# A change to a kernel

A Trainium2 kernel in raw Bass. Each change is traced through the code before it is run; then its result is given, and at the end why.

## The inputs

From the reference program:

~~~python
D_MODEL = 1024
BATCH = 1
SEQ = 512
DEPTH = 1
POOL_WINDOWS = (2, 4, 8, 16)
POOL_GROUPS = len(POOL_WINDOWS)
POOL_GROUP_W = 128
POOL_W = POOL_GROUPS * POOL_GROUP_W
N_HEADS = 8
HEAD_DIM = 64
N_KV_GROUPS = 2
HEADS_PER_GROUP = N_HEADS // N_KV_GROUPS
ATTN_W = N_HEADS * HEAD_DIM
KV_W = N_KV_GROUPS * HEAD_DIM
N_KV_SLOTS = 6
N_NSA_BRANCHES = 3
CMP_BLOCK = 32
CMP_STRIDE = 16
CMP_HIDDEN = 128
SEL_BLOCK = 64
N_SELECT = 16
WINDOW = 512
QUERY_CHUNK = 16
ROPE_THETA = 500000.0
ROT_DIM = HEAD_DIM // 4
N_MERGE = 2
D_FF = 2816
CONV_WIDTH = 3
IN_W = POOL_W + ATTN_W + N_KV_SLOTS * KV_W + N_HEADS * N_NSA_BRANCHES + N_MERGE * D_MODEL
RMS_EPS = 1e-6
NEG_INF = -1e30
SEL_FORCE = 1e9
CHUNK = 64
EPS = 1e-6
GDN_HEADS = 4
GDN_DK = 128
GDN_DV = 128
GDN_CONV = 4
ATT_HEADS = 8
ATT_DH = 64
ATT_BAND = 9
REL_CLIP = 128
FFN_CONV = 3
KEY_A = GDN_HEADS * GDN_DK
VAL_A = GDN_HEADS * GDN_DV
WIDTH_B = ATT_HEADS * ATT_DH
D_IN = sum(IN_SIZES)
CONV_A = 2 * KEY_A + VAL_A
def setup_inputs(seed=0):
    out = dict(first_inputs(seed))
    for name, value in second_inputs(seed + 1).items():
        if name != "x":
            out[name + "_2"] = value
    return out
def setup_inputs(seed=0):
    import zlib
    import numpy as np
    out = dict(_drawn_inputs(seed))
    spreads = {}
    factors = {'q_norm_g': 8.0,
     'k_norm_g': 8.0,
     'cmp_pe': 3.353,
     'conv_b': 8.0,
     'norm_mix_w_2': 6.161,
     'gdn_norm_w_2': 8.0,
     'norm_ffn_w_2': 15.711,
     'conv_ffn_b_2': 16.729,
     'norm_final_w_2': 7.487,
     'rel_bias_2': 4.087}
    for name, (base, spread) in spreads.items():
        noise = np.random.default_rng([zlib.crc32(name.encode()), seed]).standard_normal(out[name].shape)
        drawn = base * np.exp(spread * noise) if base else spread * noise
        out[name] = jnp.asarray(drawn.astype(out[name].dtype))
    for name, factor in factors.items():
        out[name] = (out[name] * factor).astype(out[name].dtype)
    return out
~~~

## The kernel

This version passes the check below. Parts that the changes do not touch are left out, as marked.

~~~python
from contextlib import ExitStack
import numpy as np
import concourse.bass as bass
from concourse import mybir
F32 = mybir.dt.float32
F32R = mybir.dt.float32r
I32 = mybir.dt.int32
ALU = mybir.AluOpType
ACT = mybir.ActivationFunctionType
AXX = mybir.AxisListType.X
P = 128
T = 512
D = 1024
DK = D // P
FF = 2816
FK = FF // P
NT = T // P
NH = 8
DH = 64
GH = 4
CH = 64
NCH = T // CH
NCMP = (T - 32) // 16 + 1
NEG = -1.0e30
EPS = 1e-6
CMP_PIECES = 8
SLOT = 11 * P
STAGES = [
# ... lines 29 to 32 left out
PIECES = 4
def fill_plan(steps):
    plan, total = {}, 0
    for name, n, num, den in steps:
        start = total
        for i in range(n):
            behind = start + num * (i + 1) // den
            plan[name, i] = (total, behind)
            total = behind
    return plan, total
FILL2, FILLED2 = fill_plan([("start", 1, 3, 1), ("norm", 8, 2, 1), ("gates", 2, 3, 1), ("rows", 4, 2, 1), ("ready", 1, 3, 1), ("first", 4, 1, 1),
                            ("level", 20, 9, 10), ("chunk", 8, 3, 2), ("out", 4, 3, 1), ("turn", 4, 2, 1),
                            ("unit", 16, 22, 16)])
FILL1, FILLED1 = fill_plan([("start", 1, 3, 1), ("norm", 6, 2, 1), ("turn", 3, 2, 1), ("compress", 5, 1, 1), ("scores", 2, 4, 1),
                            ("unit", 32, 30, 32)])
assert FILLED1 == PIECES * 2 * DK
assert FILLED2 == PIECES * (12 + 2 * DK)
CONST = {}
# ... lines 51 to 56 left out
N_CONST = _at
PARAM = {}
# ... lines 59 to 64 left out
N_PARAM = _at
# ... lines 66 to 69 left out
    def put(name, value):
        at, n = CONST[name]
        c[:, at:at + n] = value
# ... lines 73 to 107 left out
def lin(a, b, i):
    return a + b * i if isinstance(i, int) else i * b + a
class Chunk:
    def __init__(self, first, half, i, index, loop):
        self.first, self.half, self.i, self.index, self.loop = first, half, i, index, loop
        self.slot = first % 2
    def count(self, more=0):
        return lin(self.first + more, 2 * self.half, self.i)
    def loads(self):
        return lin(16 * (self.first // 2 + 1), 16 * self.half, self.i)
def units(eng, n):
    full = n // 2
    for j in range(2):
        yield 0, j
    if full > 2:
        with eng.Fori(1, full - 1) as i:
            for j in range(2):
                yield i, j
    for u in range(2 * (full - 1), n):
        yield u // 2, u % 2
def chunk_table():
    base, at, sizes = {}, 0, []
    for name, n, per, kt in STAGES:
        base[name] = at
        sizes += [kt] * (n * per)
        at += n * per
    return base, sizes
def two_blocks(nc, t_in, out):
    BASE, SIZES = chunk_table()
    INFO = {name: (n, per, kt) for name, n, per, kt in STAGES}
    NCHUNK = len(SIZES)
    def chunk(name, i, j, q=0):
        n, per, kt = INFO[name]
        local = per * j + q
        return Chunk(BASE[name] + local, per, i, lin(local, 2 * per, i), not isinstance(i, int))
    ctx = ExitStack()
    with ctx:
        kb = 1024
        base = -(-nc.sbuf_base // 512) * 512
        def sb(name, shape, dt, at):
            return nc.alloc_sbuf_tensor_at(name, shape, dt, offset=base + int(at))
        def sem(name):
            return ctx.enter_context(nc.semaphore(name))
        at = 0
# ... lines 152 to 154 left out
        X = sb("X", [P, DK, T], F32, at); at += DK * T * 4
# ... lines 156 to 164 left out
        def area(name, shape, dt, at_kb):
            n = 4 * int(np.prod(shape[1:]))
            assert at_kb * kb + n <= arena_size, (name, at_kb, n, arena_size)
            return sb(name, shape, dt, arena + at_kb * kb)
        def const(name, *shape):
            a, n = CONST[name]
            v = consts[:, a:a + n]
            if len(shape) == 2:
                v = v.rearrange("p (a b) -> p a b", a=shape[0])
            return v
        def param(name, a=0, n=None):
            at, size = PARAM[name]
            return params[:, at + a:at + a + (size - a if n is None else n)]
# ... lines 178 to 186 left out
        KC, VC, VS, VW, KS, KW, GT = range(8, 15)
# ... lines 188 to 240 left out
        state = area("state", [P, 2, GH, P], F32, 88)
# ... lines 242 to 274 left out
        banks = ctx.enter_context(nc.psum_tensor("banks", [P, 8, T], F32))
        ACC, BS, BT, BO = 0, 2, 4, 6
        POOLED = (BS + 1, BT + 1)
        def bank(n, shape=None):
            v = banks[:, n, :]
            return v.rearrange("p (a b) -> p a b", a=shape) if shape else v
        late1 = nc.dram_tensor("late1_scratch", (DK, 2, P, T), F32, kind="Internal").ap()
        late2 = nc.dram_tensor("late2_scratch", (6 + DK, 2, P, T), F32, kind="Internal").ap()
        rel_dram = nc.dram_tensor("rel_scratch", (NH, 640), F32, kind="Internal").ap()
        w_loaded = [sem(f"w_loaded{s}") for s in range(2)]
        hi_ready = sem("hi_ready")
        lo_ready = sem("lo_ready")
# ... lines 287 to 361 left out
        LATE_BANK = (1, 1)
        block = ctx.enter_context(nc.Block())
        WITH_X = 4 * GH
        def corrected(k):
            return 2 * min(k + 1, WITH_X) + max(k + 1 - WITH_X, 0)
        def level(n):
            return const("level", 6, P)[:, n, :].unsqueeze(1).to_broadcast([P, NT, P])
        POOL_STEPS = [5 + gi for gi in range(4)]
        def pooling(eng, gi):
            step = [sum(POOL_STEPS[:gi])]
            def then(ins):
                step[0] += 1
                ins.then_inc(pooled, 1)
                eng.wait_ge(pooled, step[0])
            w, cur, u, d = 2 ** (gi + 1), 0, p1[:, gi, :], 1
            then(eng.tensor_copy(pool_pad[:, 0, 16:], u))
            while d < w:
                then(eng.tensor_tensor(pool_pad[:, 1 - cur, 16:], pool_pad[:, cur, 16:],
                                       pool_pad[:, cur, 16 - d:16 + T - d], ALU.add))
                cur, d = 1 - cur, 2 * d
            s, m = pool_pad[:, cur, :], pool_pad[:, 1 - cur, :]
            then(eng.tensor_scalar(m[:, 32:], s[:, 32:], 1.0 / w, None, ALU.mult))
            then(eng.tensor_tensor(m[:, 16:32], s[:, 16:32], const("count", 4, 16)[:, gi, :], ALU.mult))
            then(eng.tensor_tensor(u, m[:, 16:], u, ALU.subtract))
        def rows(half):
            return slice(half * DH, (half + 1) * DH)
        def ahead(c, q_kt):
            if c.loop:
                return Chunk(c.first + 2, c.half, c.i, None, True), q_kt
            n = c.count() + 2
            return (Chunk(n, 0, 0, None, False), SIZES[n]) if n < NCHUNK else (None, 0)
        def low(eng, c, kt):
            eng.wait_ge(hi_ready, c.count(1))
            eng.tensor_tensor(w_lo[:, c.slot, 0:kt * P], w_raw[:, c.slot, 0:kt * P],
                              w_hi[:, c.slot, 0:kt * P], ALU.subtract).then_inc(lo_ready, 1)
        def next_low(eng, name, i, j, q=0):
            c2, kt2 = ahead(chunk(name, i, j, q), INFO[name][2])
            if c2:
                low(eng, c2, kt2)
        def wait(eng, s, value):
            if not isinstance(value, int) or value > 0:
                eng.wait_ge(s, value)
        @block.sync
        def _(sp):
            def cmp_piece(e):
                sp.dma_start(cmp_w1.rearrange("p c (e n) -> p (c e) n", e=CMP_PIECES // 2)[:, e, :],
                             t_in["cmp_w1"][e]).then_inc(cmp_in, 16)
            def load(c, name, kt):
                wait(sp, lo_ready, c.count(-1))
                sp.dma_start(w_raw[:, c.slot, 0:kt * P], t_in["w_" + name][c.index]).then_inc(w_loaded[c.slot], 16)
            def store_late(b, late, stage, n):
                sp.wait_ge(filled[b], n + 1)
                sp.dma_start(late[n // 2, n % 2], stage[:, n % 2, :]).then_inc(late_stored[b][n % 2], 16)
            def late(name, b, scratch, stage):
                n = INFO[name][0]
                for c in range(n):
                    load(chunk(name, c // 2, c % 2), name, DK)
                    if c >= 3:
                        store_late(b, scratch, stage, c - 3)
            def merge(name, b, last, late_, scratch, stage, first_gate, sg):
                n = INFO[late_][0]
                def gates(m, j):
                    sp.dma_start(sg[:, j, :, :], scratch.rearrange("n a p t -> n p a t")[m + first_gate])\
                        .then_inc(gate_in[b][j], 16)
                for i, j in units(sp, DK):
                    load(chunk(name, i, j), name, DK)
                    m = lin(j, 2, i)
                    if isinstance(m, int) and m == 0:
                        store_late(b, scratch, stage, n - 3)
                        last()
                        for j_ in range(2):
                            for half in range(2):
                                sp.wait_ge(late_stored[b][half], 16 * (first_gate + j_ + 1))
                            gates(j_, j_)
                    elif isinstance(m, int) and m == 1:
                        store_late(b, scratch, stage, n - 2)
                        store_late(b, scratch, stage, n - 1)
                        sp.wait_ge(late_stored[b][0], 16 * ((n + 1) // 2))
                        sp.wait_ge(late_stored[b][1], 16 * (n // 2))
                    else:
                        sp.wait_ge(y_nsa_done[b], m - 1)
                        gates(m, j)
            for name, n, per, kt in STAGES:
                if name == "fill1":
                    late(name, 0, late1, stage1)
                elif name == "mix1":
                    merge(name, 0, lambda: sp.wait_ge(pool_mul, 4), "fill1", late1, stage1, 0, sg1)
                elif name == "in1":
                    for i, j in units(sp, n):
                        if isinstance(i, int) and i == 0:
                            for q in range(2 * j, 2 * j + 2):
                                sp.dma_start(X[:, 2 * q:2 * q + 2, :], t_in["x"][:, 2 * q:2 * q + 2, :])\
                                    .then_inc(x_in[q], 16)
                                if q == 0:
                                    load(chunk(name, i, j), name, kt)
                        if not (isinstance(i, int) and i == 0 and j == 0):
                            load(chunk(name, i, j), name, kt)
                        if isinstance(i, int) and i == 0 and j == 1:
                            sp.dma_start(consts[:, :], t_in["consts"]).then_inc(consts_in, 16)
                        if not isinstance(i, int) and j == 0:
                            cmp_piece(i + -1)
                        elif isinstance(i, int) and i > 0:
                            cmp_piece(CMP_PIECES - n + 2 * i + j)
                elif name == "fill2":
                    late(name, 1, late2, stage2)
                elif name == "mix2":
                    merge(name, 1, lambda: sp.wait_ge(turned[1], 4), "fill2", late2, stage2, 6, sg2)
                else:
                    for i, j in units(sp, n):
                        for q in range(per):
                            load(chunk(name, i, j, q), name, kt)
            for m in range(DK):
                sp.wait_ge(y_done, m + 1)
                sp.dma_start(out[:, m, :], y_out[:, m, :]).then_inc(out_stored, 16)
            sp.wait_ge(out_stored, 16 * DK)
        @block.gpsimd
        def _(pool):
            def lows(name, plan, total):
                state = [0]
                def serve(*at):
                    upto = (plan[at][0] if at else total) // PIECES
                    while state[0] < upto:
                        next_low(pool, name, state[0] // 2, state[0] % 2)
                        state[0] += 1
                return serve
            low(pool, Chunk(0, 0, 0, None, False), DK)
            low(pool, Chunk(1, 0, 0, None, False), DK)
            for i, j in units(pool, INFO["in1"][0]):
                next_low(pool, "in1", i, j)
            pool.wait_ge(copied["in1"], 15)
            pool.wait_ge(consts_in, 16)
            pool.memset(pool_pad[:, :, 0:16], 0.0).then_inc(pad_zero, 1)
            pool.memset(kc_two[:, :, :], 0.0).then_inc(pad_zero, 1)
            pool.memset(vc_nat[:, :, :], 0.0).then_inc(pad_zero, 1)
            pool.wait_ge(pad_zero, 3)
            serve = lows("fill1", FILL1, FILLED1)
            serve("norm", 2)
            pooling(pool, 0)
            serve("norm", 4)
            pooling(pool, 1)
            serve("norm", 5)
            pool.wait_ge(n_sum, 6)
            pool.memset(cmp_blk[:, :, :, :, :], 0.0).then_inc(blk_zero, 1)
            serve("turn", 2)
            serve("compress", 4)
            pool.wait_ge(c_pe, 2)
            pool.memset(pc_t[:, :, :], 0.0).then_inc(blk_zero, 1)
            serve("scores", 0)
            serve("scores", 1)
            serve()
            pool.wait_ge(copied["in2z"], 5)
            pool.wait_ge(lo_ready, BASE["fill2"] + 2)
            pool.memset(gb_rows[:, :], 0.0).then_inc(blk_zero, 1)
            serve = lows("fill2", FILL2, FILLED2)
            for h in range(GH):
                if h < 3:
                    serve("rows", h + 1)
                if h == 2:
                    serve("ready", 0)
                pool.wait_ge(d_dve, 11 * (h + 1) if h < 2 else 11 * GH)
                pool.tensor_tensor(b_t[:, (h + 2) % GH, :, :], a_t[:, h, :, :], level(0), ALU.mult).then_inc(i_mask, 1)
            for k in range(5 * GH):
                pool.wait_ge(i_bx, k + 1)
                pool.wait_ge(i_y, min(k + 1, GH))
                pool.tensor_tensor(b_t[:, (k + 2) % GH, :, :], a_t[:, k % GH, :, :], level(1 + k // GH), ALU.mult)\
                    .then_inc(i_mask, 1)
                serve("first", k) if k < GH else serve("level", k - GH)
            for k in range(4 * GH, 5 * GH):
                serve("level", k)
            for c in range(NCH):
                serve("chunk", c)
            for n in range(4):
                serve("out", n)
            for v in range(4):
                serve("turn", v)
            pool.wait_ge(rel_loaded, 16)
            pool.memset(rel[0:CH, :, 0:CH], NEG).then_inc(blk_zero, 1)
            serve()
        @block.scalar
        def _(act):
            def high(c, kt):
                act.wait_ge(w_loaded[c.slot], c.loads())
                wait(act, chunk_done, c.count(-1))
                act.activation(w_hi[:, c.slot, 0:kt * P], w_raw[:, c.slot, 0:kt * P], ACT.Copy)\
                    .then_inc(hi_ready, 1)
            def next_high(name, i, j, q=0):
                c2, kt2 = ahead(chunk(name, i, j, q), INFO[name][2])
                if c2:
                    high(c2, kt2)
            def plain(name, behind_pair=None):
                for i, j in units(act, INFO[name][0]):
                    next_high(name, i, j)
                    if behind_pair and isinstance(i, int) and i == 0 and j == 1:
                        behind_pair()
            def late(name, plan, total):
                state = [0]
                def serve(*at):
                    upto = (plan[at][0] if at else total) // PIECES
                    while state[0] < upto:
                        next_high(name, state[0] // 2, state[0] % 2)
                        state[0] += 1
                return serve
            def logs_and_exps():
                act.preload_act_table_set("natural_log_exp_and_others")
            def norm(n):
                logs_and_exps()
                act.wait_ge(mean_done, n + 1)
                act.activation(rms_inv[:, :], bank(BS), ACT.Ln, bias=EPS, scale=1.0 / D).then_inc(ln_done, 1)
                act.wait_ge(ln_done, n + 1)
                act.activation(rms_inv[:, :], rms_inv[:, :], ACT.Exp, scale=-0.5).then_inc(inv_done, 1)
            def gained(n, m, j):
                if n < 4:
                    act.activation(h_hi[:, m, :], X[:, m, :], ACT.Copy, scale=gains[:, m + DK * n, :])\
                        .then_inc(hh_done, 1)
                wait(act, sum_done, m + (DK * n - 1))
                act.activation(sq_ring[:, j, :], X[:, m, :], ACT.Square).then_inc(sq_done, 1)
            def residual(name, n):
                for m in range(DK):
                    i, j = m // 2, m % 2
                    for q in range(INFO[name][1]):
                        next_high(name, i, j, q)
                    act.wait_ge(x_done, lin(DK * (n - 1) + j + 1, 2, i))
                    gained(n, lin(j, 2, i), j)
            def merge(name, b, sg, mt, mix_hi):
                for i, j in units(act, DK):
                    m = lin(j, 2, i)
                    act.wait_ge(gate_in[b][j], lin(16, 16, i))
                    act.activation(sg[:, j, :, :], sg[:, j, :, :], ACT.Sigmoid).then_inc(gate_sig[b], 1)
                    next_high(name, i, j)
                    act.wait_ge(mixed[b], lin(j + 1, 2, i))
                    act.activation(mix_hi[:, m, :], mt[:, 2, :], ACT.Copy).then_inc(mix_hh[b], 1)
            def ffn(name, b, steps):
                for i, j in units(act, FK):
                    next_high(name, i, j, 0)
                    act.wait_ge(conv_done[b], lin(steps * j + 4, 2 * steps, i))
                    act.activation(t_gate[:, j, :], t_gate[:, j, :], ACT.Silu).then_inc(silu_done[b], 1)
                    next_high(name, i, j, 1)
                    act.wait_ge(gated[b], lin(j + 1, 2, i))
                    act.activation(act_hi[:, lin(j, 2, i), :], t_gate[:, j, :], ACT.Copy).then_inc(act_hh[b], 1)
            def inverse_roots(tiles, sq, rt, s_sq, s_ms, s_ln, s_inv, s_used, scale, serve=None):
                def square(n):
                    wait(act, s_ms, n - 1)
                    act.activation(sq[:, n % 2, :], tiles[n], ACT.Square).then_inc(s_sq, 1)
# ... lines 605 to 607 left out
                for n in range(len(tiles)):
# ... lines 609 to 614 left out
                    if serve:
                        serve("norm", n)
                    if n + 2 < len(tiles):
                        square(n + 2)
# ... lines 619 to 645 left out
            def fetch(n, first):
                act.dma_start(p2b[:, first:first + 4, :].rearrange("p (n a) t -> p n a t", a=2),
                              late2[first // 2:first // 2 + 2].rearrange("n a p t -> p n a t"))\
                    .then_inc(qkv_in[n], 16)
# ... lines 650 to 659 left out
            def tables():
                act.wait_ge(start_step, 9)
                act.activation(rope[:, 1, :], angle[:, 1, :], ACT.Sin).then_inc(sin_done, 1)
                act.activation(rope[:, 0, :], angle[:, 2, :], ACT.Sin).then_inc(sin_done, 1)
                act.wait_ge(start_step, 11)
                act.dma_start(rel_dram, rel_ext[:, :]).then_inc(rel_stored, 16)
                act.dma_start(cmp_w2[:, :, :], t_in["cmp_w2"]).then_inc(cmp_in, 16)
                act.dma_start(pool_w[:, :, :], t_in["pool_w"]).then_inc(cmp_in, 16)
# ... lines 668 to 751 left out
            for h in range(GH):
# ... lines 753 to 763 left out
                act.activation(gd_last[:, h, :], gam_row[:, CH - 1:T:CH], ACT.Copy).then_inc(d_act, 1)
                serve("rows", h)
            serve("ready", 0)
            for h in range(GH):
                serve("first", h)
            for k in range(5 * GH):
                act.wait_ge(i_bx, GH + k + 1)
                wait(act, i_pe, corrected(k - 2) if k >= 2 else 0)
                act.activation(bx[:, k % 2, :, :], bank(BT + k % 2, NT), ACT.Copy).then_inc(i_cp, 1)
                serve("level", k)
            for h in range(GH):
                act.wait_ge(r_w, 2 * h + 1)
# ... lines 776 to 780 left out
            for p in range(NT):
                serve("chunk", 2 * p)
                serve("chunk", 2 * p + 1)
                act.wait_ge(r_o, 2 * p + 2)
                act.activation(o_nat[:, p, :, :], bank(BO + p % 2, GH), ACT.Copy).then_inc(r_ocp, 1)
# ... lines 786 to 807 left out
            for v in range(4):
                serve("turn", v)
                act.wait_ge(turned[1], v + 1)
                act.activation(v2_nat[:, :, v * P:(v + 1) * P], bank(BO + v % 2, NT), ACT.Copy)\
# ... lines 812 to 814 left out
            merge("mix2", 1, sg2, mt2, mix2_hi)
            residual("out2", 3)
            norm(3)
            ffn("up2", 1, 8)
            residual("down2", 4)
            norm(4)
        @block.vector
        def _(dve):
            def sub(out_, a, b):
                return dve.tensor_tensor(out_, a, b, ALU.subtract)
            def gained(n, m, j, first):
                if n < 4:
                    dve.wait_ge(hh_done, m + (DK * n + 1))
                    dve.scalar_tensor_tensor(h_lo[:, m, :], X[:, m, :], gains[:, m + DK * n, :], h_hi[:, m, :],
                                             ALU.mult, ALU.subtract).then_inc(hl_done, 1)
                dve.wait_ge(sq_done, m + (DK * n + 1))
                if first:
                    dve.tensor_copy(sq_sum[:, :], sq_ring[:, j, :]).then_inc(sum_done, 1)
                else:
                    dve.wait_ge(sum_done, m + DK * n)
                    dve.tensor_tensor(sq_sum[:, :], sq_sum[:, :], sq_ring[:, j, :], ALU.add).then_inc(sum_done, 1)
            def scaled(dst, src):
                return dve.tensor_tensor(dst, src, rms_inv[:, :], ALU.mult)
            def late(name, b, plan, total, stage):
                state = [0]
                def serve(*at):
                    upto = (plan[at][0] if at else total) // PIECES
                    while state[0] < upto:
                        n = state[0]
                        dve.wait_ge(chunk_done, chunk(name, n // 2, n % 2).count(1))
                        wait(dve, late_stored[b][n % 2], 16 * (n // 2))
                        scaled(stage[:, n % 2, :], bank(ACC + (n + LATE_BANK[b]) % 2)).then_inc(filled[b], 1)
                        state[0] += 1
                return serve
            def residual(name, n):
                per = INFO[name][1]
                for i, j in units(dve, DK):
                    m = lin(j, 2, i)
                    for q in range(per - 1):
                        next_low(dve, name, i, j, q)
                    dve.wait_ge(chunk_done, chunk(name, i, j, per - 1).count(1))
                    dve.tensor_tensor(X[:, m, :], X[:, m, :], bank(ACC + j), ALU.add).then_inc(x_done, 1)
                    gained(n, m, j, isinstance(i, int) and m == 0)
                    next_low(dve, name, i, j, per - 1)
            def copy_tiles(name, dst, lows=False):
                for i, j in units(dve, INFO[name][0]):
                    dve.wait_ge(chunk_done, chunk(name, i, j).count(1))
                    scaled(dst[:, lin(j, 2, i), :], bank(ACC + j)).then_inc(copied[name], 1)
                    if lows:
                        next_low(dve, name, i, j)
            def merge(name, b, sg, mt, mix_hi, mix_lo):
                dve.wait_ge(lo_ready, BASE[name] + 2)
                for i, j in units(dve, DK):
                    m = lin(j, 2, i)
                    dve.wait_ge(gate_sig[b], lin(j + 1, 2, i))
                    dve.wait_ge(first_half[b], lin(j + 1, 2, i))
                    wait(dve, mixed[b], m)
                    dve.tensor_tensor(mt[:, 0, :], bank(BS), sg[:, j, 0, :], ALU.mult).then_inc(y_pool_done[b], 1)
                    dve.wait_ge(chunk_done, chunk(name, i, j).count(1))
                    dve.tensor_tensor(mt[:, 1, :], bank(BS + 1), sg[:, j, 1, :], ALU.mult).then_inc(y_nsa_done[b], 1)
                    dve.wait_ge(y_pool_done[b], lin(j + 1, 2, i))
                    dve.wait_ge(y_nsa_done[b], lin(j + 1, 2, i))
                    wait(dve, mix_hl[b], m)
                    dve.tensor_tensor(mt[:, 2, :], mt[:, 0, :], mt[:, 1, :], ALU.add).then_inc(mixed[b], 1)
                    next_low(dve, name, i, j)
                    dve.wait_ge(mix_hh[b], lin(j + 1, 2, i))
                    sub(mix_lo[:, m, :], mt[:, 2, :], mix_hi[:, m, :]).then_inc(mix_hl[b], 1)
            def ffn(name, b, steps):
                prm = param("conv1" if b == 0 else "conv2").rearrange("p (f w) -> p f w", w=4)
                def conv(dst, src, raw, f, done, i, j):
                    def w(k):
                        return prm[:, f, k:k + 1]
                    wait(dve, conv_done[b], lin(done + 4 - steps, 2 * steps, i))
                    scaled(raw, src).then_inc(conv_done[b], 1)
                    dve.wait_ge(conv_done[b], lin(done + 1, 2 * steps, i))
                    wait(dve, act_hl[b], lin(j - 1, 2, i))
# ... lines 891 to 897 left out
                for i, j in units(dve, FK):
                    f = lin(j, 2, i)
                    val = t_val[:, j, :]
                    dve.wait_ge(chunk_done, chunk(name, i, j, 0).count(1))
                    conv(t_gate[:, j, :], bank(ACC), t_raw[:, 0, :], f, steps * j, i, j)
                    next_low(dve, name, i, j, 0)
                    dve.wait_ge(chunk_done, chunk(name, i, j, 1).count(1))
                    if b == 0:
                        wait(dve, gated[b], lin(j - 1, 2, i))
                        scaled(val, bank(ACC + 1)).then_inc(conv_done[b], 1)
                    else:
                        conv(val, bank(ACC + 1), t_raw[:, 1, :], lin(FK + j, 2, i), steps * j + 4, i, j)
                    next_low(dve, name, i, j, 1)
                    dve.wait_ge(conv_done[b], lin(steps * j + steps, 2 * steps, i))
                    dve.wait_ge(silu_done[b], lin(j + 1, 2, i))
# ... lines 913 to 915 left out
            def attention(a, mask, serve, gated_=False):
                n = len(a.pairs)
                for s in range(n + 5):
# ... lines 919 to 954 left out
                    if s < n:
                        serve("unit", s)
                serve()
            step = [0]
            def start(ins):
                step[0] += 1
                ins.then_inc(start_step, 1)
                dve.wait_ge(start_step, step[0])
# ... lines 963 to 965 left out
            TURN = (6.28125, 0.0019350051879882812, 3.019915981956753e-07)
            MAGIC = 12582912.0
# ... lines 968 to 974 left out
            for part in TURN:
                start(dve.scalar_tensor_tensor(ang, turns, -part, ang, ALU.mult, ALU.add))
            start(dve.scalar_tensor_tensor(tmp, ang, -1.0, ang, ALU.mult, ALU.max))
            start(dve.tensor_scalar(tmp, tmp, -1.0, float(np.pi / 2), ALU.mult, ALU.add))
            dve.wait_ge(rel_in, 16)
            start(dve.tensor_scalar(rel_ext[:, 0:256], rel_row[:, 1:257], DH ** 0.5, None, ALU.mult))
            start(dve.tensor_scalar(rel_ext[:, 256:640], rel_row[:, 256:257].to_broadcast([NH, 384]), DH ** 0.5,
                                    None, ALU.mult))
            dve.wait_ge(inv_done, 1)
            copy_tiles("in1", p1)
            tiles = [(t, param("q_gain")) for t in (4, 5, 6, 7)] + [(KS, param("k_gain", 1, 1)),
                                                                   (KW, param("k_gain", 2, 1))]
            dve.wait_ge(sin_done, 2)
            dve.wait_ge(rel_stored, 16)
            def rotate(n):
                x = p1[:, tiles[n][0], :]
                dve.wait_ge(n_gain, n + 1)
                wait(dve, n_sum, n - 1)
                dve.tensor_tensor(nr_c[:, n % 2, :], x, rope[:, 0, :], ALU.mult).then_inc(n_cos, 1)
                dve.wait_ge(n_rot, n + 1)
                dve.tensor_tensor(nr_s[:, n % 2, :], bank(BT + n % 2), rope[:, 1, :], ALU.mult).then_inc(n_sin, 1)
                dve.wait_ge(n_cos, n + 1)
                dve.wait_ge(n_sin, n + 1)
                dve.tensor_tensor(x, nr_c[:, n % 2, :], nr_s[:, n % 2, :], ALU.add).then_inc(n_sum, 1)
            serve = late("fill1", 0, FILL1, FILLED1, stage1)
            for n, (t, gain) in enumerate(tiles):
                dve.wait_ge(n_inv, n + 1)
                dve.scalar_tensor_tensor(p1[:, t, :], p1[:, t, :], gain, nr_r[:, n % 2, :], ALU.mult, ALU.mult)\
                    .then_inc(n_gain, 1)
                if n:
                    rotate(n - 1)
                serve("norm", n)
            rotate(5)
            serve("turn", 0)
            dve.wait_ge(blk_zero, 1)
            pe_ = param("pe").rearrange("p (c l) -> p c l", c=2)
            for c in range(2):
                for g in range(2):
                    src = p1[rows(g), KC + c, :].rearrange("p (a b) -> p b a", b=16)
                    for l2 in range(2):
                        dve.tensor_tensor(cmp_blk[rows(g), c, 16 * l2:16 * l2 + 16, g, :], src[:, :, l2:l2 + NCMP],
                                          pe_[rows(g), c, 16 * l2:16 * l2 + 16].unsqueeze(2).to_broadcast(
                                              [DH, 16, NCMP]), ALU.add).then_inc(blk_done, 1)
            for n in (1, 2):
                serve("turn", n)
            dve.wait_ge(pooled, sum(POOL_STEPS[:2]))
            pooling(dve, 2)
            serve("compress", 0)
            pooling(dve, 3)
            for n in (1, 2):
                serve("compress", n)
            dve.wait_ge(c_act, 8)
            dve.scalar_tensor_tensor(kc_t[:, :], banks[:, BO, 0:NCMP], param("k_gain", 0, 1), kc_tmp[:, 1, :],
                                     ALU.mult, ALU.mult).then_inc(c_dve, 1)
            dve.wait_ge(c_dve, 1)
            dve.tensor_tensor(kc_tmp[:, 2, :], kc_t[:, :], rope[:, 0, 31:T:16], ALU.mult).then_inc(c_dve, 1)
            serve("compress", 3)
            dve.wait_ge(c_pe, 8)
            dve.tensor_tensor(kc_tmp[:, 3, :], banks[:, BT, 0:NCMP], rope[:, 1, 31:T:16], ALU.mult)\
# ... lines 1034 to 1036 left out
            for half in range(2):
                dve.tensor_tensor(kc_two[rows(half), half, :], kc_tmp[rows(half), 2, :], kc_tmp[rows(half), 3, :],
                                  ALU.add).then_inc(c_dve, 1)
            for gi in range(4):
                dve.wait_ge(yp_h, gi + 1)
                dve.scalar_tensor_tensor(yp_lo[:, gi, :], bank(POOLED[gi % 2]), param("pool_scale", gi, 1),
                                         yp_hi[:, gi, :], ALU.mult, ALU.subtract).then_inc(yp_l, 1)
            serve("compress", 4)
            flat = cmp_s[:, :, :, :, :].rearrange("p a b c n -> p (a b c) n")
            wide = [P, 32, NCMP]
# ... lines 1047 to 1058 left out
            sub(flat, flat, cmp_red[:, 0, :].unsqueeze(2).to_broadcast(wide)).then_inc(s_dve, 1)
            serve("scores", 0)
            dve.wait_ge(s_act, 1)
            dve.tensor_reduce(cmp_red[:, 1, :], flat, AXX, ALU.add).then_inc(s_dve, 1)
            serve("scores", 1)
            dve.wait_ge(s_dve, 7)
            dve.reciprocal(cmp_red[:, 2, :], cmp_red[:, 1, :]).then_inc(s_dve, 1)
# ... lines 1066 to 1085 left out
            for i, j in units(dve, 12):
                t = lin(j, 2, i)
                src, raw, dst = bank(ACC + j), cv_raw[:, j, :], cv[:, j, :]
                dve.wait_ge(chunk_done, chunk("in2c", i, j).count(1))
                wait(dve, cv_done, lin(5 * j - 5, 10, i))
                scaled(raw, src).then_inc(cv_done, 1)
# ... lines 1092 to 1094 left out
                for k in range(1, 4):
                    dve.wait_ge(cv_done, lin(5 * j + k + 1, 10, i))
                    dve.scalar_tensor_tensor(dst[:, k:], raw[:, 0:T - k], taps[:, t, 3 - k:4 - k], dst[:, k:],
                                             ALU.mult, ALU.add).then_inc(cv_done, 1)
                next_low(dve, "in2c", i, j)
            copy_tiles("in2z", p2a[:, 12:17, :], True)
            g = slice(32, 32 + GH)
# ... lines 1102 to 1128 left out
            def every(mask):
                return mask.unsqueeze(1).to_broadcast(sq3)
            def per_token(c_):
                return c_.unsqueeze(2).to_broadcast(sq3)
            dve.wait_ge(l_out, 8)
            for h in range(GH):
# ... lines 1135 to 1139 left out
                for half in range(2):
                    e = CH - 1 if half == 0 else P - 1
                    sub(gd_kd[rows(half), h, :], banks[rows(half), BS, e:T:P],
                        gd_cols[rows(half), :, 32 + h]).then_inc(d_dve, 1)
                dve.wait_ge(d_pe, 6 * h + 2)
                dve.tensor_tensor(beta_strict[:, :, :], bank(BS + 1, NT), every(const("strict")), ALU.mult)\
# ... lines 1146 to 1173 left out
            def update(k):
                h = k % GH
                if k < WITH_X:
                    dve.wait_ge(i_pe, corrected(k) - 1)
                    sub(x_inv[:, h, :, :], x_inv[:, h, :, :], bank(BS + k % 2, NT)).then_inc(i_x, 1)
                dve.wait_ge(i_pe, corrected(k))
                sub(y_inv[:, h, :, :], y_inv[:, h, :, :], bank(BO + k % 2, NT)).then_inc(i_y, 1)
# ... lines 1181 to 1183 left out
            for c in range(NCH):
# ... lines 1185 to 1198 left out
                for h in range(GH):
                    new = bank(BT + c % 2, GH)[:, h, :]
                    if c == 0:
                        dve.tensor_copy(state[:, 0, h, :], new).then_inc(r_s, 1)
                    else:
                        dve.scalar_tensor_tensor(state[:, c % 2, h, :], state[:, (c - 1) % 2, h, :],
# ... lines 1205 to 1238 left out
        def _(pe):
            def product(c, dst, hi, lo, ks, first, last, done, ready=None):
                for n, (ks_, kr) in enumerate(ks):
                    w_h = w_hi[:, c.slot, ks_ * P:(ks_ + 1) * P]
                    w_l = w_lo[:, c.slot, ks_ * P:(ks_ + 1) * P]
                    if ready:
                        pe.wait_ge(ready[0], ready[1] + kr + 1)
                    pe.matmul(dst, w_h, hi[:, kr, :], start=first and n == 0, stop=False)
                    pe.matmul(dst, w_h, lo[:, kr, :], start=False, stop=False)
                    mm = pe.matmul(dst, w_l, hi[:, kr, :], start=False, stop=last and n == len(ks) - 1)
                if done:
                    mm.then_inc(done, 1)
            def late(name, b, plan, total, before):
                state = [0]
                def fill(*at):
                    upto = plan[at][1] if at else total
                    while state[0] < upto:
                        n, r = state[0] // PIECES, state[0] % PIECES
                        c = chunk(name, n // 2, n % 2)
                        if r == 0:
                            pe.wait_ge(lo_ready, c.count(1))
                            if n < 2:
                                pe.wait_ge(before[0], before[1] - 1 + n)
                            wait(pe, filled[b], n - 1)
                        ks = [(k, k) for k in range(2 * r, 2 * r + 2)]
                        product(c, bank(ACC + (n + LATE_BANK[b]) % 2), h_hi, h_lo, ks, r == 0, r == PIECES - 1,
                                chunk_done if r == PIECES - 1 else None)
                        state[0] += 1
                return fill
            def whole(n, off=0):
                return [(k, off + k) for k in range(n)]
            def norm(n):
                if n == 0:
                    pe.wait_ge(consts_in, 16)
                pe.wait_ge(sum_done, DK * (n + 1))
                pe.matmul(bank(BS), ones, sq_sum[:, :], start=True, stop=True).then_inc(mean_done, 1)
            def linear(name, n, used, per=1, mean=True):
                for i, j in units(pe, INFO[name][0]):
                    c = chunk(name, i, j)
                    pe.wait_ge(lo_ready, c.count(1))
                    wait(pe, used, lin(per * (j - 2) + 1, 2 * per, i))
                    first = isinstance(i, int) and i == 0 and j == 0
                    if first and mean and n:
                        pe.wait_ge(x_done, DK * n - 1)
                    product(c, bank(ACC + j), h_hi, h_lo, whole(DK), True, True, chunk_done,
                            (hl_done, DK * n) if first and mean else None)
                    if first and mean:
                        norm(n)
            def residual(name, n, hi, lo, split_):
                nchunk, kt = INFO[name][1], INFO[name][2]
                for i, j in units(pe, DK):
                    wait(pe, x_done, lin(DK * (n - 1) + j - 1, 2, i) if not (isinstance(i, int) and i == 0) else 0)
                    for q in range(nchunk):
                        c = chunk(name, i, j, q)
                        pe.wait_ge(lo_ready, c.count(1))
                        first = isinstance(i, int) and i == 0 and j == 0
                        product(c, bank(ACC + j), hi, lo, whole(kt, kt * q), q == 0, q == nchunk - 1, chunk_done,
                                (split_, 0) if first else None)
            def merge(name, b, y1, y2, nlate):
                for i, j in units(pe, DK):
                    m = lin(j, 2, i)
                    c = chunk(name, i, j)
                    pe.wait_ge(lo_ready, c.count(1))
                    wait(pe, y_pool_done[b], m)
                    product(c, bank(BS), *y1, [(k, k) for k in range(4)], True, True, first_half[b])
                    wait(pe, y_nsa_done[b], m)
                    product(c, bank(BS + 1), *y2, [(4 + k, k) for k in range(4)], True, True, chunk_done)
                pe.wait_ge(filled[b], nlate)
            def ffn(name, b, n, steps):
                for i, j in units(pe, FK):
                    first = isinstance(i, int) and i == 0 and j == 0
                    for q in range(2):
                        c = chunk(name, i, j, q)
                        pe.wait_ge(lo_ready, c.count(1))
                        if q == 0 and not first:
                            pe.wait_ge(conv_done[b], lin(steps * (j - 1) + 1, 2 * steps, i))
# ... lines 1315 to 1322 left out
                pe.wait_ge(conv_done[b], steps * (FK - 1) + 5)
            def turn(dst, src, n=P, last=None):
                return pe.transpose(dst, src, ident[0:n, 0:n])
            def attention(a, q_tile, k_tile, v_tile, first_values=None, fill=None):
# ... lines 1327 to 1367 left out
            def rotate(n):
                pe.wait_ge(n_gain, n + 1)
                wait(pe, n_sin, n - 1)
                pe.matmul(bank(BT + n % 2), const("rot"), p1[:, tiles[n], :], start=True, stop=True)\
                    .then_inc(n_rot, 1)
# ... lines 1373 to 1406 left out
            for c in range(2):
                pe.wait_ge(c_act, c + 1)
                turn(banks[:, BT + c, 0:2 * NCMP], hid[:, c, :], 2 * NCMP).then_inc(c_pe, 1)
            fill("compress", 1)
            pe.wait_ge(c_act, 3)
# ... lines 1412 to 1488 left out
                def free(n):
                    if h:
                        pe.wait_ge(d_dve, b + n)
# ... lines 1492 to 1610 left out
def diagonals(rows_dram):
    view = rows_dram[0:NH, 0:T]
    return bass.AP(tensor=view.tensor, offset=view.offset, ap=[[1, P], [640, NH], [1, T]])
def by_tiles(w, columns=None):
    k, m = w.shape
    if columns is None:
        t = w.reshape(k // P, P, m // P, P)
    else:
        t = np.zeros((k, len(columns), P), w.dtype)
        for n, cols in enumerate(columns):
            for at, a, b in cols:
                t[:, n, at:at + b - a] = w[:, a:b]
        t = t.reshape(k // P, P, len(columns), P)
    return np.ascontiguousarray(t.transpose(2, 1, 0, 3)).reshape(t.shape[2], P, -1)
def by_columns(v):
    return v.reshape(-1, P).T
def kernel(**inputs):
# ... lines 1628 to 1631 left out
    def straight(first, n):
        return [[(0, first + P * t, first + P * (t + 1))] for t in range(n)]
    def gate_pairs(first):
        return [[(0, at, at + P)] for m in range(DK) for at in (first + P * m, first + D + P * m)]
# ... lines 1636 to 1642 left out
    def gate_and_value(w):
        t = by_tiles(w)
        return np.stack([t[:FK], t[FK:]], 1).reshape(2 * FK, P, -1)
    def in_halves(w):
        t = by_tiles(w)
        return np.ascontiguousarray(t.reshape(DK, P, 2, -1).transpose(0, 2, 1, 3)).reshape(2 * DK, P, -1)
# ... lines 1649 to 1674 left out
    def put(name, value, rows_=slice(0, P)):
        at, n = PARAM[name]
        prm[rows_, at:at + n] = value
# ... lines 1678 to 1685 left out
    def taps(w, b=None):
        rows_ = [by_columns(x) for x in w] + ([by_columns(b)] if b is not None else [])
        return np.stack(rows_, 2).reshape(P, -1)
# ... lines 1689 to 1696 left out
    t_in = {name: nc.dram_tensor("in_" + name, v.shape, mybir.dt.from_np(v.dtype), kind="ExternalInput").ap()
            for name, v in feeds.items()}
    out = nc.dram_tensor("out_t", (P, DK, T), F32, kind="ExternalOutput").ap()
# ... lines 1700 to 1704 left out
~~~

## The check

Each version is built for the chip and then run in the instruction-level simulator with its race detector on. The run must end, and the outputs must be finite and agree with the reference within bounds. A version can fail by a data race, a semaphore race, a deadlock, NaN or inf, wrong values, a read of memory that it has not written, or a refusal by the build. The simulator fills memory that was never written with NaN and refuses most reads of bytes that still belong to an earlier tile.

## Change 1, to the kernel above

~~~diff
--- before.py
+++ after.py
@@ -476,14 +476,6 @@
             sp.wait_ge(out_stored, 16 * DK)
         @block.gpsimd
         def _(pool):
-            def lows(name, plan, total):
-                state = [0]
-                def serve(*at):
-                    upto = (plan[at][0] if at else total) // PIECES
-                    while state[0] < upto:
-                        next_low(pool, name, state[0] // 2, state[0] % 2)
-                        state[0] += 1
-                return serve
             low(pool, Chunk(0, 0, 0, None, False), DK)
             low(pool, Chunk(1, 0, 0, None, False), DK)
             for i, j in units(pool, INFO["in1"][0]):
@@ -494,30 +486,15 @@
             pool.memset(kc_two[:, :, :], 0.0).then_inc(pad_zero, 1)
             pool.memset(vc_nat[:, :, :], 0.0).then_inc(pad_zero, 1)
             pool.wait_ge(pad_zero, 3)
-            serve = lows("fill1", FILL1, FILLED1)
-            serve("norm", 2)
             pooling(pool, 0)
-            serve("norm", 4)
             pooling(pool, 1)
-            serve("norm", 5)
             pool.wait_ge(n_sum, 6)
             pool.memset(cmp_blk[:, :, :, :, :], 0.0).then_inc(blk_zero, 1)
-            serve("turn", 2)
-            serve("compress", 4)
             pool.wait_ge(c_pe, 2)
             pool.memset(pc_t[:, :, :], 0.0).then_inc(blk_zero, 1)
-            serve("scores", 0)
-            serve("scores", 1)
-            serve()
             pool.wait_ge(copied["in2z"], 5)
-            pool.wait_ge(lo_ready, BASE["fill2"] + 2)
             pool.memset(gb_rows[:, :], 0.0).then_inc(blk_zero, 1)
-            serve = lows("fill2", FILL2, FILLED2)
             for h in range(GH):
-                if h < 3:
-                    serve("rows", h + 1)
-                if h == 2:
-                    serve("ready", 0)
                 pool.wait_ge(d_dve, 11 * (h + 1) if h < 2 else 11 * GH)
                 pool.tensor_tensor(b_t[:, (h + 2) % GH, :, :], a_t[:, h, :, :], level(0), ALU.mult).then_inc(i_mask, 1)
             for k in range(5 * GH):
@@ -525,18 +502,8 @@
                 pool.wait_ge(i_y, min(k + 1, GH))
                 pool.tensor_tensor(b_t[:, (k + 2) % GH, :, :], a_t[:, k % GH, :, :], level(1 + k // GH), ALU.mult)\
                     .then_inc(i_mask, 1)
-                serve("first", k) if k < GH else serve("level", k - GH)
-            for k in range(4 * GH, 5 * GH):
-                serve("level", k)
-            for c in range(NCH):
-                serve("chunk", c)
-            for n in range(4):
-                serve("out", n)
-            for v in range(4):
-                serve("turn", v)
             pool.wait_ge(rel_loaded, 16)
             pool.memset(rel[0:CH, :, 0:CH], NEG).then_inc(blk_zero, 1)
-            serve()
         @block.scalar
         def _(act):
             def high(c, kt):
@@ -836,15 +803,24 @@
             def scaled(dst, src):
                 return dve.tensor_tensor(dst, src, rms_inv[:, :], ALU.mult)
             def late(name, b, plan, total, stage):
-                state = [0]
+                state, owed = [0], []
+                def settle():
+                    while owed:
+                        n = owed.pop()
+                        next_low(dve, name, n // 2, n % 2)
                 def serve(*at):
                     upto = (plan[at][0] if at else total) // PIECES
+                    settle()
                     while state[0] < upto:
+                        settle()
                         n = state[0]
                         dve.wait_ge(chunk_done, chunk(name, n // 2, n % 2).count(1))
                         wait(dve, late_stored[b][n % 2], 16 * (n // 2))
                         scaled(stage[:, n % 2, :], bank(ACC + (n + LATE_BANK[b]) % 2)).then_inc(filled[b], 1)
                         state[0] += 1
+                        owed.append(n)
+                    if not at or at[0] not in ("unit", "level", "chunk", "rows"):
+                        settle()
                 return serve
             def residual(name, n):
                 per = INFO[name][1]
@@ -863,7 +839,6 @@
                     if lows:
                         next_low(dve, name, i, j)
             def merge(name, b, sg, mt, mix_hi, mix_lo):
-                dve.wait_ge(lo_ready, BASE[name] + 2)
                 for i, j in units(dve, DK):
                     m = lin(j, 2, i)
                     dve.wait_ge(gate_sig[b], lin(j + 1, 2, i))
@@ -996,6 +971,7 @@
                 dve.wait_ge(n_cos, n + 1)
                 dve.wait_ge(n_sin, n + 1)
                 dve.tensor_tensor(x, nr_c[:, n % 2, :], nr_s[:, n % 2, :], ALU.add).then_inc(n_sum, 1)
+            dve.wait_ge(lo_ready, BASE["fill1"] + 2)
             serve = late("fill1", 0, FILL1, FILLED1, stage1)
             for n, (t, gain) in enumerate(tiles):
                 dve.wait_ge(n_inv, n + 1)
~~~

### Trace

1. The hunks in the diff's order.
   - Pool, helper `lows` removed: it called `next_low` (reads `w_raw`, `w_hi`; writes `w_lo`; waits `hi_ready`; increments `lo_ready`).
   - Pool, fill1 part: all `serve` calls removed. `pooling`, the `cmp_blk` and `pc_t` memsets and their waits `n_sum`, `c_pe` stay.
   - Pool, fill2 part: `wait_ge(lo_ready, BASE["fill2"] + 2)` and all `serve` calls removed. The `gb_rows` and `rel` memsets and the `b_t` products stay.
   - Vector `late`: a list `owed` and `settle()`, which issues `next_low(dve, ...)`. It runs at the start of each serve and before each chunk, and also at the end unless the step is unit, level, chunk or rows.
   - Vector `merge`: `wait_ge(lo_ready, BASE[name] + 2)` removed.
   - Vector, before fill1: `wait_ge(lo_ready, BASE["fill1"] + 2)` added.

2. Semaphore ownership of `lo_ready`. Pool issues chunks 0 and 1, then one `next_low` per in1 chunk. `copied["in1"]` reaching 15 gives 15 in1 chunks, taken as followed by fill1, so Pool's lows are chunks 0..16 and the count ends at 17 = 15 + 2. Vector's first low is now in fill1, behind `dve.wait_ge(lo_ready, BASE["fill1"] + 2)`, which is that 17. From there every increment comes from Vector: fill1, mix1, residual, ffn, in2c, in2z, fill2 and onwards. The removed waits guarded changes of engine that no longer exist. Does the new wait itself hang? Low 16 needs high 16, which needs `chunk_done` 15. The last in1 product gives that, and Vector has drained the in1 banks in `copy_tiles` by then. It closes.

3. Completeness of lows. fill1 has 64 pieces, so 16 chunks. Serving n issues low n+2, so n = 0..15 gives local chunks 2..17, the last two being mix1's 0 and 1. `owed` holds one entry at most, since `settle()` runs before each append. The final `serve()` has `at` empty, so it settles n = 15 too. fill2 has 112 pieces, 28 chunks, and ends the same way. No low is lost or doubled, and program order matches chunk order.

4. Memory order for a moved low. Example: n = 5, low of chunk 7, slot parity of its global number. Vector waits `hi_ready >= c.count(1)`. Scalar's `high` waited for `w_loaded` and for `chunk_done >= c.count(-1)`, the product of the chunk two earlier that used the same slot. So `w_lo` is free of TensorE reads, and `w_hi` and `w_raw` are full. The operands are those of the existing Vector `next_low` calls, all SBUF slices over the same partitions. Next, SP: load c waits `lo_ready` c-1, and `store_late` c-4 before it waits `filled` c-3. For c = n+2 that is n-1, and Vector has already issued `scaled` for n. No cycle there.

5. Can Vector's immediate settle wait for a high that Scalar issues only later? FILL1 totals: norm0..5 = 3,5,7,9,11,13; turn 15,17,19; compress 21..25; scores 26,30; unit from 34. At norm1 the bound is 5//4 = 1, so n = 0 is served and low 2 is needed. Scalar calls `serve("norm", 1)` in the loop trip that yields the inverse, and Vector waited for `n_inv` 2 before its serve. Scalar then waits for `w_loaded` and for the same `chunk_done`. Trips 3 and 5 (n = 1, 2) behave alike. For turn1 (n = 3), compress0 (n = 4), compress3 (n = 5) and scores1 (n = 6), Scalar's placement is in lines left out.

6. Does TensorE ask for a low before Vector settles it? It asks for chunk m at piece 4m.
   - scores0 covers pieces 26..29 and starts chunk 7; that low is settled at compress3.
   - scores1 covers 30..33 and starts chunk 8; its low comes from Vector's `serve("scores", 1)`, the same named step. Before it Vector waits for `s_act` 1 and issues a reduction of SBUF data. The printed lines show no TensorE result needed between `serve("scores", 0)` and that serve.
   - unit: n = 7 is served at unit 0 and settled at unit 1; chunk 9 (piece 36) starts at unit 3. n = 8 is served at unit 3 and settled at unit 4; chunk 10 starts at unit 7.

7. The same for FILL2: rows 25,27,29,31; ready 33; first 36..39; level from 40; chunk 58,59,61,62,64,65,67,68; out 70,73,76,79; turn 82,84,86,88; unit 90 to 112.
   - rows0 serves n = 5 and owes low 7. Settlement is at rows1, while TensorE starts chunk 7 (piece 28) in rows1. rows2 owes low 8, settled at rows3, where piece 32 begins. These have no step of slack. A hang needs Vector's serve of that row to stand behind a TensorE result issued after that row's fill; both call sites are in lines left out.
   - level0 owes low 11, settled at level1; chunk 11 starts at level5. level18 owes 15, settled at level19; it starts at step chunk1.
   - chunk2 owes 16, settled at chunk3; needed at chunk4. chunk7 owes 18, settled at the head of `serve("out", 0)`; needed at piece 72 inside out0, again with no slack.
   - unit5 owes 25, settled at unit6, needed at unit7. unit8 owes 26, settled at unit9, needed at unit10. unit11 owes 27, settled at unit12, needed at unit13.

8. Does deferral suit Scalar's order? Scalar's `serve("rows", h)` stands at the end of its head loop; Vector asks for that high only at its next serve. Scalar's `serve("level", k)` follows `i_bx` and the copy, and Vector again asks one step later. For chunk steps Scalar serves 2p and 2p+1 before waiting `r_o` 2p+2; Vector needs high 16 at chunk3, which Scalar issues at chunk2 after `r_o` 2. Each of these places is one where an immediate request would be tight, and the deferral loosens it. `serve("first", 0)` is immediate (n = 8), and Scalar reaches its own `serve("first", 0)` straight after rows and ready.

9. Waits removed from Pool. Its lows waited only for `hi_ready`. The `cmp_blk` memset keeps `n_sum` 6, `pc_t` keeps `c_pe` 2, `gb_rows` keeps `copied["in2z"]` 5 and `rel` keeps `rel_loaded`. The `b_t` products keep `d_dve`, `i_bx` and `i_y`. Whether an arena alias leaned on the lost `hi_ready` waits rests on areas left out; no printed line shows it. Pool shares no semaphore with the moved lows after the handover.

10. Weighing. Ownership, counts, completeness and slot reuse close. The remaining risk is a deadlock at the zero-slack places (gates1, rows1, rows3, out0, scores1), and nothing printed turns them into a cycle. The riskiest new access is Vector's write of `w_lo` during the fills. It is closed by `eng.wait_ge(hi_ready, c.count(1))` behind Scalar's `wait(act, chunk_done, c.count(-1))`, with `dve.wait_ge(lo_ready, BASE["fill1"] + 2)` closing the handover. The forecast is a pass, with deadlock as the next most likely outcome.

Verdict before the run: it passes the check (chance of passing: 74 in 100).

### Result

The version passed the check. It also gave the right result on a Trainium2 chip.

## Why change 1 passed

A near version deadlocked:

~~~text
DeadlockException: Deadlock detected!
simulate(): machine quiescent with 28 timeline(s) still parked — deadlock:
  core 0 I-1212: parked on SemWait { wait: SyncWait { sync_type: semaphore, id: 198, ant_name: Some("s_pe"), wait_mode: sem_ge_imm, wait_value: Some(3), wait_reg: None }, receive_overhead_ns: 8 }
  core 0 I-241: parked on SemWait { wait: SyncWait { sync_type: semaphore, id: 103, ant_name: Some("lo_ready"), wait_mode: sem_ge_imm, wait_value: Some(24), wait_reg: None }, receive_overhead_ns: 0 }
[cut]
~~~

From that version to this one:

~~~diff
--- before.py
+++ after.py
@@ -820,5 +820,5 @@
                         state[0] += 1
                         owed.append(n)
-                    if not at:
+                    if not at or at[0] not in ("unit", "level", "chunk", "rows"):
                         settle()
                 return serve
~~~

The tightest place is `serve("scores", 1)`. The plan gives 30 finished pieces there, and 30 // 4 = 7, so Vector serves n = 6 and owes the low half of fill1 chunk 8. TensorE's fill for the same step runs to piece 34. Chunk 8 starts at piece 32, behind `pe.wait_ge(lo_ready, c.count(1))`, which is 15 + 8 + 1 = 24.

The line `if not at or at[0] not in ("unit", "level", "chunk", "rows"):` settles that debt inside the scores step.

The near version had `if not at:`. The low of chunk 8 stayed owed until `serve("unit", 0)`. Its message shows I-241 parked on `lo_ready` at exactly 24. I-1212 is parked on `s_pe` at 3. Likely this is Vector, or an engine that it waits for, needing a TensorE result issued behind the blocked fill; the message names no engine and those lines are left out.

The rule comes from the code and the message: a deferred increment must not stand behind a result that the engine waiting for it issues behind that wait. The four names still deferred leave either whole steps or a settlement at the head of the step that needs it. The simulator run and the chip run passed.

The trace in hindsight. The forecast was right. Step 6 decided it: it placed chunk 8 in scores1 and found its low settled by "the same named step". That is the wait for 24 in the near version. The trace did not say that the name list in the condition is what settles it there.

The recounted plans agree: scores at 26 and 30, rows at 25, 27, 29, 31, chunk7 at 68 and out0 at 70.

Step 5 rested on left-out lines for Scalar's call sites, step 7 on those for Vector's and TensorE's, and step 9 on the unseen arena. The result settles the doubts over rows1, rows3, out0 and scores1: no cycle arises there.

To carry over. When an increment is deferred to the next call of a paced helper, find for each deferred step the consumer's piece that waits for it, and check that nothing the producer waits for before that next call is issued behind that piece.
